# A change to a kernel

A Trainium2 kernel in Tile for eight cores. Each change is traced through the code before it is run; then its result is given, and at the end why.

## The inputs

From the reference program:

~~~python
D_MODEL = 1024
BATCH = 1
SEQ = 1024
DEPTH = 1
CHUNK = 64
N_MIXERS = 2
D_FF = 2816
N_Q_HEADS = 16
N_KV_HEADS = 4
HEAD_DIM = 64
GQA_GROUP = N_Q_HEADS // N_KV_HEADS
Q_DIM = N_Q_HEADS * HEAD_DIM
KV_DIM = N_KV_HEADS * HEAD_DIM
QKV_DIM = Q_DIM + 2 * KV_DIM
WINDOW = 128
WINDOW_CHUNKS = WINDOW // CHUNK
N_PREV_CHUNKS = WINDOW_CHUNKS - 1
KEY_SPAN = WINDOW_CHUNKS * CHUNK
EXPAND = 2
D_INNER = EXPAND * D_MODEL
SSM_HEAD_DIM = 64
SSM_HEADS = D_INNER // SSM_HEAD_DIM
SSM_GROUPS = 8
HEADS_PER_GROUP = SSM_HEADS // SSM_GROUPS
D_STATE = 128
CONV_WIDTH = 4
CONV_DIM = D_INNER + 2 * SSM_GROUPS * D_STATE
IN_PROJ_DIM = D_INNER + CONV_DIM + SSM_HEADS
DT_MIN = 0.001
DT_MAX = 0.1
NORM_EPS = 1e-6
kernel_name = "hybrid_swa_sink_mamba2_macaron"
~~~

The reference program's inputs, by name, type and shape, before any split over the cores:

~~~text
x: bfloat16 [1, 1024, 1024]
ffn1_norm: bfloat16 [1, 1024]
ffn1_w_gate: bfloat16 [1, 1024, 2816]
ffn1_w_up: bfloat16 [1, 1024, 2816]
ffn1_w_down: bfloat16 [1, 2816, 1024]
mix_norm: bfloat16 [1, 1024]
ffn2_norm: bfloat16 [1, 1024]
ffn2_w_gate: bfloat16 [1, 1024, 2816]
ffn2_w_up: bfloat16 [1, 1024, 2816]
ffn2_w_down: bfloat16 [1, 2816, 1024]
attn_w_qkv: bfloat16 [1, 1024, 1536]
attn_b_qkv: bfloat16 [1, 1536]
attn_sinks: bfloat16 [1, 16]
attn_w_o: bfloat16 [1, 1024, 1024]
attn_b_o: bfloat16 [1, 1024]
ssm_w_in: bfloat16 [0, 1024, 6176]
ssm_conv_w: bfloat16 [0, 4, 4096]
ssm_conv_b: bfloat16 [0, 4096]
ssm_dt_bias: bfloat16 [0, 32]
ssm_a_log: bfloat16 [0, 32]
ssm_d: bfloat16 [0, 32]
ssm_norm: bfloat16 [0, 2048]
ssm_w_out: bfloat16 [0, 2048, 1024]
final_norm: bfloat16 [1024]
~~~

## The kernel

This version passes the check below.

~~~python
import numpy as np
import concourse.bass as bass
from concourse import mybir
from concourse.libnrt import (
    PhysicalAddress,
    get_dma_mask_from_physical,
    logical_to_physical_core_id,
)
F32 = mybir.dt.float32
F16 = mybir.dt.float16
BF16 = mybir.dt.bfloat16
ALU = mybir.AluOpType
ACTF = mybir.ActivationFunctionType
AX = mybir.AxisListType
POOL = mybir.EngineType.Pool
ORDERED = {POOL, mybir.EngineType.SP, mybir.EngineType.PE, mybir.EngineType.DVE, mybir.EngineType.Activation}
P = 128
D = 1024
KT = 8
FS = 1408
CH = [256, 384, 384, 384]
CH0 = [0, 256, 640, 1024]
ASCALE = 1.0 / 16.0
def input_shard_spec():
    return {
        "ffn1_w_gate": (None, None, "hbm"),
        "ffn1_w_up": (None, None, "hbm"),
        "ffn1_w_down": (None, "hbm", None),
        "ffn2_w_gate": (None, None, "hbm"),
        "ffn2_w_up": (None, None, "hbm"),
        "ffn2_w_down": (None, "hbm", None),
        "attn_w_o": (None, "hbm", None),
        "attn_sinks": (None, "hbm"),
    }
def kernel(tc, ins, outs):
    nc = tc.nc
    out = outs[0]
    first_np = np.ones((8, P, 3), np.float32)
    first_np[:, :, 1] = 0.0
    first_np[0:2, :, 0] = 0.0
    first_np[0:2, :, 1] = 1.0
    first_np[0:2, 0:64, 2] = 0.5
    first_dram = nc.inline_tensor(first_np, name="first_chunk")
    ident_dram = nc.inline_tensor(np.eye(P, dtype=np.float16), name="ident16")
    from contextlib import ExitStack
    with ExitStack() as es:
        cst = es.enter_context(tc.sbuf_pool(name="cst", bufs=1))
        wp = es.enter_context(tc.sbuf_pool(name="wp", bufs=1))
        ap = es.enter_context(tc.sbuf_pool(name="ap", bufs=1))
        sp = es.enter_context(tc.sbuf_pool(name="sp", bufs=2))
        sgp = es.enter_context(tc.sbuf_pool(name="sgp", bufs=4))
        acc = es.enter_context(tc.psum_pool(name="acc", bufs=6))
        yps = es.enter_context(tc.psum_pool(name="yps", bufs=1))
        es.enter_context(tc.manual_schedule(engines=ORDERED))
        ident = cst.tile([P, P], F16, name="ident")
        rows1 = cst.tile([8, P], BF16, name="rows1")
        stream = []
        def after(d, other, reason):
            tc.add_manual_dep(
                d.ins, other.ins.name, mybir.DependencyInfo(mybir.DependencyClass.Sync, mybir.DependencyReason.DATA), reason=reason
            )
        held = []
        def release(n, gate=None):
            for i in range(min(n, len(held))):
                wload(*held.pop(0), gate=gate if i == 0 else None)
        def hold(dst, src, depth=3):
            held.append((dst, src, depth))
        def wload(dst, src, depth=3, gate=None):
            d = nc.sync.dma_start(out=dst, in_=src)
            if len(stream) >= depth:
                after(d, stream[-depth], "short weight queue")
            if gate is not None:
                after(d, gate, "the exchange goes first")
            stream.append(d)
        direct = wload
        pids = [nc.scalar.partition_id()]
        x_sb = [ap.tile([P, D], BF16, name=f"x{b}") for b in range(2)]
        def load_x(b, sl):
            q, pid = (nc.scalar, nc.sync)[b], pids[b]
            q.dma_start(out=x_sb[b][:, sl], in_=ins["x"][0][bass.ds((pid // 2) * P + b * 512, P), sl])
        H = [slice(0, 512), slice(512, 1024)]
        PIECES = [slice(0, 384), slice(384, 768), slice(768, 1024)]
        for sl in H:
            load_x(0, sl)
        nc.scalar.preload_act_table(ACTF.Exp)
        def load_gu(n, c, depth=3):
            wload = direct if n == 1 else hold
            wg = wp.tile([P, KT, CH[c]], BF16, name=f"wg_{n}_{c}", tag=f"wg{c}")
            wu = wp.tile([P, KT, CH[c]], BF16, name=f"wu_{n}_{c}", tag=f"wu{c}")
            ks = 4 if c == 0 else 2
            for k in range(0, KT, ks):
                for t, s in ((wg, "gate"), (wu, "up")):
                    src = ins[f"ffn{n}_w_{s}"][0].rearrange("(k p) f -> p k f", p=P)
                    wload(t[:, k : k + ks, :], src[:, k : k + ks, CH0[c] : CH0[c] + CH[c]], depth)
                    if n == 1 and c == 0 and k == 0 and s == "gate":
                        nc.sync.dma_start(out=ident[:], in_=ident_dram[:])
                        nc.sync.dma_start(out=rows1[:], in_=ins["ffn1_norm"][0].rearrange("(k p) -> k p", p=P))
                        pids.append(nc.sync.partition_id())
                if n == 1 and c == 0 and k == 0:
                    load_x(1, slice(0, 1024))
            return wg, wu
        def load_wd(n, depth=3):
            wload = direct if n == 1 else hold
            tiles = [wp.tile([P, 2 if f < 10 else 1, D], BF16, name=f"wd_{n}_{f}", tag=f"wd{f}") for f in range(0, 11, 2)]
            src = ins[f"ffn{n}_w_down"][0].rearrange("(k p) d -> p k d", p=P)
            for p, sl in enumerate(PIECES):
                for i, t in enumerate(tiles):
                    wload(t[:, :, sl], src[:, 2 * i : min(2 * i + 2, 11), sl], depth + (0, 0, 2)[p])
            return [tiles[f // 2][:, f % 2, :] for f in range(11)]
        gu1 = [load_gu(1, c, 5) for c in range(4)]
        wd1 = load_wd(1, 5)
        hb_s = pids[1] % 2
        wqkv = ins["attn_w_qkv"][0].rearrange("(k p) f -> p k f", p=P)
        wk = wp.tile([P, KT, P], BF16, name="wk")
        wv = wp.tile([P, KT, P], BF16, name="wv")
        wq = wp.tile([P, KT, 512], BF16, name="wq")
        wo = wp.tile([P, 4, D], BF16, name="wo")
        boB = cst.tile([P, D], BF16, name="boB")
        fnB = cst.tile([P, D], BF16, name="fnB")
        def load_k(k, gate=None):
            wload(wk[:, k : k + 4, :], wqkv[:, k : k + 4, bass.ds(hb_s * 128 + 1024, 128)], 7, gate)
        load_k(0)
        wosrc = ins["attn_w_o"][0].rearrange("(k p) d -> p k d", p=P)
        def load_attn(gate):
            for k in (0, 4):
                wload(wv[:, k : k + 4, :], wqkv[:, k : k + 4, bass.ds(hb_s * 128 + 1280, 128)], 4, gate=None if k else gate)
            for j in (0, 256):
                for k in (0, 4):
                    wload(wq[:, k : k + 4, j : j + 256], wqkv[:, k : k + 4, bass.ds(hb_s * 512 + j, 256)], 4)
            wload(boB[:], ins["attn_b_o"][:, :].to_broadcast([P, D]), 4)
            wload(wo[:, 0, :], wosrc[:, 0, :], 4)
        def load_wo(gate):
            for k in range(1, 4):
                wload(wo[:, k, :], wosrc[:, k, :], 4, gate=gate if k == 1 else None)
        def load_ffn2():
            gu = [load_gu(2, c) for c in range(4)]
            wd = load_wd(2)
            hold(fnB[:], ins["final_norm"][None, :].to_broadcast([P, D]))
            return gu, wd
        warm_w = cst.tile([P, 512], BF16, name="warm_w")
        nc.vector.memset(warm_w[:], 0.0)
        def keep_warm(n):
            wps = acc.tile([P, 512], F32, name="wps", tag="acc")
            for i in range(n):
                nc.tensor.matmul(wps[:], warm_w[:, 0:P], warm_w[:], start=True, stop=True)
        keep_warm(5)
        ident_b = cst.tile([P, P], BF16, name="ident_b")
        nc.vector.tensor_copy(ident_b[:], ident[:])
        mhalf = cst.tile([P, 1], F32, name="mhalf")
        nc.vector.memset(mhalf[:], -0.5)
        cols = cst.tile([P, 32], F32, name="cols")
        cols1 = cst.tile([P, 8], F32, name="cols1")
        cols_ps = acc.tile([P, 32], BF16, name="cols_ps", tag="acc")
        nc.tensor.transpose(cols_ps[:, 0:8], rows1[:], ident_b[0:8, 0:8])
        nc.vector.tensor_copy(cols1[:], cols_ps[:, 0:8])
        keep_warm(8)
        rows = cst.tile([32, P], BF16, name="rows")
        bvB = cst.tile([P, P], BF16, name="bvB")
        sinkB = cst.tile([P, 8], BF16, name="sinkB")
        first = cst.tile([P, 3], F32, name="first")
        k_own = cst.tile([P, 2, 64], F16, name="k_own")
        nsink = cst.tile([P, 2, 2, 2], F32, name="nsink")
        sinkf = cst.tile([P, 2, 2, 2], F32, name="sinkf")
        def load_consts():
            pid_g = nc.gpsimd.partition_id()
            hb_g = pid_g % 2
            bq = ins["attn_b_qkv"]
            nc.gpsimd.memset(rows[:], 0.0)
            nc.gpsimd.dma_start(out=rows[8:16, :], in_=ins["mix_norm"][0].rearrange("(k p) -> k p", p=P))
            nc.gpsimd.dma_start(out=rows[16:24, :], in_=ins["ffn2_norm"][0].rearrange("(k p) -> k p", p=P))
            nc.gpsimd.dma_start(out=rows[0:4, :], in_=bq[0][bass.ds(hb_g * 512, 512)].rearrange("(k p) -> k p", p=P))
            nc.gpsimd.dma_start(out=rows[4:5, :], in_=bq[:, bass.ds(hb_g * 128 + 1024, 128)])
            nc.gpsimd.dma_start(out=bvB[:], in_=bq[:, bass.ds(hb_g * 128 + 1280, 128)].to_broadcast([P, P]))
            nc.gpsimd.dma_start(out=sinkB[:], in_=ins["attn_sinks"][:, :].to_broadcast([P, 8]))
            nc.gpsimd.dma_start(out=first[:], in_=first_dram[bass.ds(pid_g, 1), :, :].rearrange("o p c -> (o p) c"))
        def prep_consts():
            cps = acc.tile([P, 32], BF16, name="cps", tag="acc")
            nc.tensor.transpose(cps[:, 0:24], rows[0:24, :], ident_b[0:24, 0:24])
            nc.vector.tensor_copy(cols[:, 0:24], cps[:, 0:24])
            for h in range(2):
                src = sinkB[:, 4 * h : 4 * h + 4].rearrange("p (j e) -> p e j", e=2)
                nc.vector.tensor_scalar(nsink[:, h], src, -1.0, None, op0=ALU.mult)
                nc.vector.tensor_copy(sinkf[:, h], src)
        def square_act(x, ss, add):
            junk = sp.tile([P, 512], F16, name="junk", tag="junk")
            nc.scalar.activation(junk[:, 0 : x.shape[-1]], x, ACTF.Square, scale=1.0 / 32.0, accum_out=ss)
            if add:
                nc.gpsimd.tensor_scalar(ss, ss, add, None, op0=ALU.add)
        def square_dve(x, ss, init):
            junk = sp.tile([P, 512], F16, name="junkv", tag="junkv")
            nc.vector.tensor_tensor_reduce(junk[:, 0 : x.shape[-1]], x, x, 1.0 / 1024.0, init, ALU.mult, ALU.add, ss)
        def rstd_of(ss):
            r = sp.tile([P, 1], F32, name="rstd", tag="rstd")
            nc.gpsimd.tensor_tensor(r[:], ss, mhalf[:], op=ALU.pow)
            return r
        KORD = [0, 1, 5, 2, 3, 4, 6, 7]
        def normalize(x_t, r):
            hn = sp.tile([P, D], F16, name="hn", tag="hn")
            nc.vector.tensor_scalar(hn[:, 0:256], x_t[:, 0:256], r[:], None, op0=ALU.mult)
            nc.vector.tensor_scalar(hn[:, 256:640], x_t[:, 256:640], r[:], None, op0=ALU.mult)
            nc.scalar.activation(hn[:, 640:1024], x_t[:, 640:1024], ACTF.Copy, scale=r[:])
            return hn
        def to_T(hn, wc, widx, dst, order=((0, 2), (5, 3), (2, 3))):
            for a, n in order:
                tp = acc.tile([P, n, P], F16, name="tp", tag="acc")
                for k in range(n):
                    nc.tensor.transpose(tp[:, k, :], hn[:, (a + k) * P : (a + k + 1) * P], ident[:])
                if a < 5:
                    nc.vector.tensor_tensor(
                        dst[:, a : a + n, :], tp[:], wc[:, widx + a : widx + a + n].unsqueeze(2).to_broadcast([P, n, P]), op=ALU.mult
                    )
                else:
                    for k in range(n):
                        nc.scalar.activation(dst[:, a + k, :], tp[:, k, :], ACTF.Copy, scale=wc[:, widx + a + k : widx + a + k + 1])
        CI = [(c, fi) for c in range(4) for fi in range(CH[c] // P)]
        def gate_up_mm(wgu, fs, hT, units=None, gu=None):
            n = len(fs)
            if gu is None:
                gu = acc.tile([P, 2, n, P], F32, name="gu", tag="acc")
            for j, i in units or [(j, i) for i in range(n) for j in range(2)]:
                c, fi = CI[fs[i]]
                for k in KORD:
                    nc.tensor.matmul(
                        gu[:, j, i, :], wgu[c][j][:, k, fi * P : (fi + 1) * P], hT[:, k, :], start=(k == KORD[0]), stop=(k == KORD[-1])
                    )
            return gu
        def silu(gu, n):
            th = sgp.tile([P, 2, P], F32, name="th", tag="th")
            nc.scalar.activation(th[:, 0:n], gu[:, 0], ACTF.Tanh, scale=0.5)
            vv = sgp.tile([P, 2, P], F32, name="vv", tag="vv")
            nc.vector.scalar_tensor_tensor(vv[:, 0:n], th[:, 0:n], 1.0, gu[:, 0], op0=ALU.add, op1=ALU.mult)
            return vv
        def times_up(gu, vv, fs, act):
            n = len(fs)
            nc.vector.scalar_tensor_tensor(act[:, fs[0] : fs[0] + n, :], gu[:, 1], 0.5 * ASCALE, vv[:, 0:n], op0=ALU.mult, op1=ALU.mult)
        def gate_up_act(gu, fs, act):
            times_up(gu, silu(gu, len(fs)), fs, act)
        def gate_up(wgu, fs, hT, act):
            gate_up_act(gate_up_mm(wgu, fs, hT), fs, act)
        def new_y(own_banks=True):
            if own_banks:
                return [yps.tile([P, 384], F32, name="y0", tag="y0"), yps.tile([P, 384], F32, name="y1", tag="y1"), None]
            return [None, None, None]
        def y_tile(y, i):
            if y[i] is None:
                y[i] = acc.tile([P, PIECES[i].stop - PIECES[i].start], F32, name=f"y{i}", tag="acc")
            return y[i]
        def down(y, i, act, wd, fs=range(11)):
            y_tile(y, i)
            for f in fs:
                nc.tensor.matmul(y[i][:], act[:, f, :], wd[f][:, PIECES[i]], start=(f == 0), stop=(f == 10))
        class Exchange:
            def __init__(self, key, y, base, mul):
                self.key, self.y, self.base, self.mul = key, y, base, mul
                self.ys = sp.tile([P, D], F16, name="ys", tag="ys")
                self.xr = sp.tile([P, D], F32, name="xr", tag="xr")
                self.xn = ap.tile([P, D], F32, name="xn%d%d" % key, tag="x%d%d" % (key[0] % 2, key[1]))
                self.ss = sp.tile([P, 3], F32, name="ss", tag="ss3")
            def evict(self, i, eng):
                sl = PIECES[i]
                if eng is nc.scalar:
                    return nc.scalar.activation(self.ys[:, sl], self.y[i][:], ACTF.Copy, scale=self.mul)
                return nc.vector.tensor_scalar(self.ys[:, sl], self.y[i][:], self.mul, None, op0=ALU.mult)
            def send(self, pieces=range(3)):
                dst = yrecv[self.key]
                for arm in arms():
                    pa = phys(arm, (arm.logical % 8) ^ 1)
                    for i in pieces:
                        sl = PIECES[i]
                        cc.remote_dma(
                            dst[:, sl],
                            self.ys[:, sl],
                            remote_sem=sem_y[self.key][i],
                            pid=pa.pnc,
                            routing_id=pa.rid,
                            dma_engine_mask=mask_of(arm, pa),
                        )
            def base_add(self, i):
                sl = PIECES[i]
                nc.vector.scalar_tensor_tensor(self.xr[:, sl], self.y[i][:], self.mul, self.base[:, sl], op0=ALU.mult, op1=ALU.add)
            def base_add_pool(self, i):
                sl = PIECES[i]
                nc.gpsimd.tensor_tensor(self.xr[:, sl], self.ys[:, sl], self.base[:, sl], op=ALU.add)
            def merge(self, i):
                sl = PIECES[i]
                dst = yrecv[self.key]
                cc.wait_inc(sem_y[self.key][i], 16, acquire=[dst[:, sl]])
                nc.vector.tensor_tensor(self.xn[:, sl], dst[:, sl], self.xr[:, sl], op=ALU.add)
            def square(self, i):
                sl, ss = PIECES[i], self.ss
                if i < 2:
                    square_act(self.xn[:, sl], ss[:, i : i + 1], (1e-6, None)[i])
                else:
                    square_dve(self.xn[:, sl], ss[:, 2:3], ss[:, 0:1])
            def first(self):
                self.evict(0, nc.scalar)
                self.base_add(0)
            def second(self, merge0=True):
                last = self.evict(1, nc.scalar)
                if merge0:
                    self.merge(0)
                self.base_add(1)
                return last
            def third(self):
                self.evict(2, nc.scalar)
                self.send()
                self.base_add(2)
            def rest(self, merge0=False):
                if merge0:
                    self.merge(0)
                self.square(0)
                for i in (1, 2):
                    self.merge(i)
                    self.square(i)
            def rstd(self):
                ss = self.ss
                nc.gpsimd.tensor_tensor(ss[:, 2:3], ss[:, 2:3], ss[:, 1:2], op=ALU.add)
                return rstd_of(ss[:, 2:3])
        MF = 0.5 / ASCALE
        hT1 = [ap.tile([P, KT, P], F16, name=f"hT1_{b}") for b in range(2)]
        act1 = [ap.tile([P, 11, P], F16, name=f"act1_{b}", tag=f"act{b}") for b in range(2)]
        ss = [sp.tile([P, 2], F32, name="ss", tag="ss") for b in range(2)]
        square_act(x_sb[0][:, 0:512], ss[0][:, 0:1], 1e-6)
        square_dve(x_sb[0][:, 512:1024], ss[0][:, 1:2], ss[0][:, 0:1])
        r0 = rstd_of(ss[0][:, 1:2])
        hn0 = normalize(x_sb[0], r0)
        square_act(x_sb[1][:, 0:512], ss[1][:, 0:1], 1e-6)
        to_T(hn0, cols1, 0, hT1[0], ((0, 2), (2, 3), (5, 3)))
        square_dve(x_sb[1][:, 512:1024], ss[1][:, 1:2], ss[1][:, 0:1])
        r1 = rstd_of(ss[1][:, 1:2])
        gus = [gate_up_mm(gu1, (0,), hT1[0])]
        hn1 = normalize(x_sb[1], r1)
        gus.append(gate_up_mm(gu1, (1,), hT1[0]))
        to_T(hn1, cols1, 0, hT1[1], ((0, 2), (2, 3), (5, 3)))
        for f in range(2):
            gate_up_act(gus[f], (f,), act1[0])
        load_consts()
        yrecv = {(s, b): ap.tile([P, D], F16, name=f"yr_{s}_{b}") for s in (1, 2, 3) for b in range(2)}
        hx_recv = [ap.tile([P, 2, P], F16, name=f"hx_recv{b}") for b in range(2)]
        hx_send = [ap.tile([P, 2, P], F16, name=f"hx_send{b}") for b in range(2)]
        gath = [ap.tile([P, 3, D], (BF16, F16)[b], name=f"gath{b}") for b in range(2)]
        gath_r = ap.tile([P, 3], F32, name="gath_r")
        for b in range(2):
            nc.gpsimd.memset(hx_send[b][0:64, 1, :], 0.0)
            nc.gpsimd.memset(gath[b][:], 0.0)
        nc.gpsimd.memset(gath_r[:], 0.0)
        cc = es.enter_context(
            tc.collective(
                replica_groups=[list(range(8))],
                shared_outs=[t[:] for t in yrecv.values()] + [h[:] for h in hx_recv] + [g[:] for g in gath] + [gath_r[:]],
                sems=24,
            )
        )
        sem_y = {k: cc.sems[3 * i : 3 * i + 3] for i, k in enumerate(yrecv)}
        sem_h = cc.sems[18:20]
        sem_g = [[cc.sems[20]] * 3, cc.sems[21:24]]
        def phys(arm, r):
            base = arm.logical - arm.logical % 8
            return PhysicalAddress.from_phys(logical_to_physical_core_id(base + r, arm.node_id_4, trn_type="TRN2"))
        def mask_of(arm, pa):
            return get_dma_mask_from_physical(arm.pa.phys, pa.phys)
        def mask8(arm, pa):
            m = mask_of(arm, pa)
            return sum(1 << i for i in [i for i in range(16) if m >> i & 1][:8])
        def arms():
            return tc.SwitchCoreId([POOL], n=512)
        def halo_send(b):
            for arm in arms():
                rk = arm.logical % 8
                pa = phys(arm, (rk + 2) % 8)
                m = mask8(arm, pa)
                if rk < 6:
                    cc.remote_dma(hx_recv[b][:], hx_send[b][:], remote_sem=sem_h[b], pid=pa.pnc, routing_id=pa.rid, dma_engine_mask=m)
                elif b == 0:
                    for o in range(2):
                        cc.remote_dma(hx_recv[o][:], hx_send[0][:], remote_sem=sem_h[o], pid=pa.pnc, routing_id=pa.rid, dma_engine_mask=m)
        qT = [ap.tile([P, 4, P], F16, name=f"qT{b}") for b in range(2)]
        kT = [ap.tile([P, 2, 192], F16, name=f"kT{b}") for b in range(2)]
        vP = [[ap.tile([P, P], F16, name=f"vP{b}{i}") for i in range(2)] for b in range(2)]
        hT2 = [ap.tile([P, KT, P], F16, name=f"hT2_{b}") for b in range(2)]
        def kv(b):
            h = hT2[b]
            kp = acc.tile([P, P], F32, name="kp", tag="acc")
            vp = acc.tile([P, P], F32, name="vp", tag="acc")
            for k in KORD:
                nc.tensor.matmul(kp[:], wk[:, k, :], h[:, k, :], start=(k == KORD[0]), stop=(k == KORD[-1]))
            for k in KORD:
                nc.tensor.matmul(vp[:], h[:, k, :], wv[:, k, :], start=(k == KORD[0]), stop=(k == KORD[-1]))
            lo, hi = slice(0, 64), slice(64, 128)
            nc.vector.tensor_scalar(kT[b][lo, 0, 64:192], kp[lo, :], cols[lo, 4:5], None, op0=ALU.add)
            nc.vector.tensor_scalar(kT[b][hi, 1, 64:192], kp[hi, :], cols[hi, 4:5], None, op0=ALU.add)
            nc.vector.tensor_copy(kT[b][hi, 0, 64:192], kT[b][lo, 0, 64:192])
            nc.vector.tensor_copy(kT[b][lo, 1, 64:192], kT[b][hi, 1, 64:192])
            nc.vector.tensor_tensor(hx_send[b][64:128, 1, :], vp[64:128, :], bvB[64:128, :], op=ALU.add)
            last = nc.vector.tensor_copy(hx_send[b][:, 0, :].rearrange("p (v t) -> p v t", v=2), kT[b][:, :, 128:192])
            halo_send(b)
            return vp, last
        def keep_own(b):
            if b == 0:
                nc.vector.tensor_scalar(k_own[:], kT[b][:, :, 64:128], first[:, 1:2], None, op0=ALU.mult)
        def v_pairs(b, vp):
            nc.vector.tensor_tensor(vP[b][1][:], vp[:], bvB[:], op=ALU.add)
            nc.vector.tensor_tensor(vP[b][0][64:128, :], vp[0:64, :], bvB[0:64, :], op=ALU.add)
        def q_proj(b, split=True, before_last=None):
            h = hT2[b]
            for jp in range(2):
                qp = acc.tile([P, 2, P], F32, name="qp", tag="acc")
                for j in range(2):
                    if jp + j == 2 and before_last is not None:
                        before_last()
                    for k in KORD:
                        nc.tensor.matmul(
                            qp[:, j, :], wq[:, k, (2 * jp + j) * P : (2 * jp + j + 1) * P], h[:, k, :], start=(k == KORD[0]), stop=(k == KORD[-1])
                        )
                for j in (2 * jp, 2 * jp + 1):
                    if jp == 0 or not split:
                        nc.scalar.activation(qT[b][:, j, :], qp[:, j - 2 * jp, :], ACTF.Identity, bias=cols[:, j : j + 1])
                    else:
                        nc.vector.tensor_scalar(qT[b][:, j, :], qp[:, j - 2, :], cols[:, j : j + 1], None, op0=ALU.add)
        def halo_k(b):
            cc.wait_inc(sem_h[b], 8, acquire=[hx_recv[b][:]])
            hk = hx_recv[b][:, 0, :].rearrange("p (v t) -> p v t", v=2)
            if b == 0:
                nc.vector.scalar_tensor_tensor(kT[b][:, :, 0:64], hk, first[:, 0:1], k_own[:], op0=ALU.mult, op1=ALU.add)
            else:
                nc.vector.tensor_copy(kT[b][:, :, 0:64], hk)
        def halo_v(b):
            if b == 0:
                nc.vector.tensor_scalar(vP[b][0][0:64, :], hx_recv[b][64:128, 1, :], first[64:128, 0:1], None, op0=ALU.mult)
            else:
                nc.vector.tensor_copy(vP[b][0][0:64, :], hx_recv[b][64:128, 1, :])
        def scores(b, h):
            sc = [acc.tile([P, 2, P], F32, name=f"sc{h}0", tag="acc"), yps.tile([P, 2, P], F32, name=f"sc{h}1", tag=f"y{h}")]
            for i in (1, 0):
                for e in range(2):
                    rs = slice(e * 64, e * 64 + 64)
                    for j in range(2):
                        nc.tensor.matmul(
                            sc[e][i * 64 : i * 64 + 64, j, :],
                            qT[b][rs, 2 * h + j, i * 64 : i * 64 + 64],
                            kT[b][rs, h, i * 64 : i * 64 + P],
                            start=True,
                            stop=True,
                        )
            return sc
        def softmax_tiles():
            pr = sp.tile([P, 2, 4, P], F16, name="pr", tag="pr")
            return [pr] + [sp.tile([P, 2, 4], F32, name=n, tag=n) for n in ("mx", "nm", "sm", "st", "ri")]
        def row_max(sc, sfx, h):
            pr, mx, nm, sm, st, ri = sfx
            sk = [t[:, h].rearrange("p e j -> p (e j)") for t in (nsink, sinkf)]
            for e in range(2):
                t = slice(2 * e, 2 * e + 2)
                nc.vector.tensor_reduce(mx[:, h, t], sc[e][:], axis=AX.X, op=ALU.max)
                nc.vector.scalar_tensor_tensor(nm[:, h, t], mx[:, h, t], -0.125, sk[0][:, t], op0=ALU.mult, op1=ALU.min)
            nc.vector.tensor_tensor(st[:, h], nm[:, h], sk[1], op=ALU.add)
        def exps(sc, sfx, h, ns=range(4)):
            pr, mx, nm, sm, st, ri = sfx
            for n in ns:
                nc.scalar.activation(
                    pr[:, h, n, :], sc[n // 2][:, n % 2, :], ACTF.Exp, bias=nm[:, h, n : n + 1], scale=0.125, accum_out=sm[:, h, n : n + 1]
                )
                if n == 1:
                    nc.scalar.activation(st[:, h], st[:, h], ACTF.Exp)
        def softmax_scale(sfx, h, b):
            pr, mx, nm, sm, st, ri = sfx
            if b == 0:
                nc.vector.scalar_tensor_tensor(ri[:, h], sm[:, h], first[:, 2:3], st[:, h], op0=ALU.mult, op1=ALU.add)
            else:
                nc.vector.tensor_tensor(ri[:, h], sm[:, h], st[:, h], op=ALU.add)
            nc.vector.reciprocal(ri[:, h], ri[:, h])
            for n in range(4):
                nc.vector.tensor_scalar(pr[:, h, n, :], pr[:, h, n, :], ri[:, h, n : n + 1], None, op0=ALU.mult)
        def p_transpose(pr, pt, h):
            for lo in (0, 2):
                pt_ps = acc.tile([P, 2, P], F16, name="pt_ps", tag="acc")
                for k in range(2):
                    nc.tensor.transpose(pt_ps[:, k, :], pr[:, h, lo + k, :], ident[:])
                if lo == 0 or h == 0:
                    nc.scalar.activation(pt[:, h, lo : lo + 2], pt_ps[:], ACTF.Copy)
                else:
                    nc.vector.tensor_copy(pt[:, h, 2:4], pt_ps[:])
        def pv(b, pt, h, oT):
            op = acc.tile([P, 2, P], F32, name="op", tag="acc")
            for e in range(2):
                for j in range(2):
                    for i in range(2):
                        nc.tensor.matmul(
                            op[e * 64 : e * 64 + 64, j, i * 64 : i * 64 + 64],
                            vP[b][i][:, h * 64 : h * 64 + 64],
                            pt[:, h, 2 * e + j, i * 64 : i * 64 + 64],
                            start=True,
                            stop=True,
                        )
            nc.scalar.activation(oT[:, 2 * h : 2 * h + 2], op[:], ACTF.Copy)
        def w_o(y, i, oT, h):
            y_tile(y, i)
            for j in (2 * h, 2 * h + 1):
                nc.tensor.matmul(y[i][:], oT[:, j, :], wo[:, j, PIECES[i]], start=(j == 0), stop=(j == 3))
        def add_bo(x):
            nc.gpsimd.tensor_tensor(x[:], x[:], boB[:], op=ALU.add)
        out_v = out[0].rearrange("(b g p) d -> b p g d", b=2, p=P)
        def final0(ex):
            xf = sp.tile([P, D], F32, name="xf", tag="xr")
            fo = ap.tile([P, D], BF16, name="fo0")
            for sl in PIECES:
                nc.vector.tensor_tensor(xf[:, sl], ex.xn[:, sl], fnB[:, sl], op=ALU.mult)
            r = ex.rstd()
            nc.vector.tensor_scalar(fo[:, 0:640], xf[:, 0:640], r[:], None, op0=ALU.mult)
            nc.scalar.activation(fo[:, 640:1024], xf[:, 640:1024], ACTF.Copy, scale=r[:])
            for arm in arms():
                rk = arm.logical % 8
                pa = phys(arm, 0)
                sl = H[rk % 2]
                if rk // 2 > 0:
                    cc.remote_dma(
                        gath[0][:, rk // 2 - 1, sl],
                        fo[:, sl],
                        remote_sem=sem_g[0][0],
                        pid=pa.pnc,
                        routing_id=pa.rid,
                        dma_engine_mask=mask8(arm, pa),
                    )
                if rk == 0:
                    cc.wait_inc(sem_g[0][0], 48, acquire=[gath[0][:]])
            nc.sync.dma_start(out=out_v[0][:, 0, :], in_=fo[:])
            nc.sync.dma_start(out=out_v[0][:, 1:4, :], in_=gath[0][:])
        xf1 = sp.tile([P, D], F16, name="xf1", tag="ys")
        def to_rank0(arm, dst, src):
            pa = phys(arm, 0)
            cc.remote_dma(
                dst,
                src,
                remote_sem=sem_g[1][arm.logical % 8 // 2 - 1],
                pid=pa.pnc,
                routing_id=pa.rid,
                dma_engine_mask=mask8(arm, pa),
            )
        def gain1(ex, i):
            sl = PIECES[i]
            nc.vector.tensor_tensor(xf1[:, sl], ex.xn[:, sl], fnB[:, sl], op=ALU.mult)
        def send_rows(half, pieces):
            for arm in arms():
                g = arm.logical % 8 // 2
                if g > 0 and arm.logical % 2 == half:
                    for i in pieces:
                        to_rank0(arm, gath[1][:, g - 1, PIECES[i]], xf1[:, PIECES[i]])
        def final1(r):
            fo = ap.tile([P, 4, D], BF16, name="fo1")
            for arm in arms():
                g = arm.logical % 8 // 2
                if g > 0 and arm.logical % 2 == 0:
                    to_rank0(arm, gath_r[:, g - 1 : g], r[:])
                if arm.logical % 8 == 0:
                    for i in range(3):
                        cc.wait_inc(sem_g[1][i], 32, acquire=[gath[1][:, i, :], gath_r[:, i : i + 1]])
            nc.vector.tensor_scalar(fo[:, 0, 0:640], xf1[:, 0:640], r[:], None, op0=ALU.mult)
            nc.scalar.activation(fo[:, 0, 640:1024], xf1[:, 640:1024], ACTF.Copy, scale=r[:])
            nc.sync.dma_start(out=out_v[1][:, 0, :], in_=fo[:, 0, :])
            for g in range(1, 4):
                nc.vector.tensor_scalar(fo[:, g, 0:800], gath[1][:, g - 1, 0:800], gath_r[:, g - 1 : g], None, op0=ALU.mult)
                nc.scalar.activation(fo[:, g, 800:1024], gath[1][:, g - 1, 800:1024], ACTF.Copy, scale=gath_r[:, g - 1 : g])
                nc.sync.dma_start(out=out_v[1][:, g, :], in_=fo[:, g, :])
        def g1(b, *fs):
            gate_up(gu1, fs, hT1[b], act1[b])
        g1(1, 0, 1)
        g1(0, 2, 3)
        g1(0, 4)
        g1(1, 2)
        g1(0, 5, 6)
        prep_consts()
        g1(1, 3)
        g1(0, 7, 8)
        g1(0, 9)
        g1(0, 10)
        y = new_y()
        ex = Exchange((1, 0), y, x_sb[0], MF)
        down(y, 0, act1[0], wd1)
        ex.first()
        ex.send((0,))
        gu4 = gate_up_mm(gu1, (4,), hT1[1], [(0, 0)])
        down(y, 1, act1[0], wd1)
        load_k(4, ex.evict(1, nc.scalar))
        ex.send((1,))
        ex.base_add(1)
        ex.merge(0)
        down(y, 2, act1[0], wd1)
        last = ex.evict(2, nc.scalar)
        ex.send((2,))
        load_attn(last)
        ex.square(0)
        ex.base_add(2)
        ex.merge(1)
        ex.square(1)
        ex.merge(2)
        ex.square(2)
        gate_up_mm(gu1, (4,), hT1[1], [(1, 0)], gu4)
        gu56 = gate_up_mm(gu1, (5, 6), hT1[1])
        r = ex.rstd()
        vv56 = silu(gu56, 2)
        hn = normalize(ex.xn, r)
        gu78 = gate_up_mm(gu1, (7, 8), hT1[1], [(0, 0), (1, 0)])
        to_T(hn, cols, 8, hT2[0])
        gate_up_act(gu4, (4,), act1[1])
        times_up(gu56, vv56, (5, 6), act1[1])
        gate_up_mm(gu1, (7, 8), hT1[1], [(0, 1)], gu78)
        x1 = [ex.xn, None]
        vp, last = kv(0)
        load_wo(last)
        gu2, wd2 = load_ffn2()
        release(8)
        keep_own(0)
        q_proj(0, False)
        gate_up_mm(gu1, (7, 8), hT1[1], [(1, 1)], gu78)
        v_pairs(0, vp)
        halo_k(0)
        halo_v(0)
        add_bo(x1[0])
        sfx = softmax_tiles()
        sc0 = scores(0, 0)
        row_max(sc0, sfx, 0)
        sc1 = scores(0, 1)
        row_max(sc1, sfx, 1)
        exps(sc0, sfx, 0)
        gu9x = gate_up_mm(gu1, (9, 10), hT1[1], [(0, 0), (1, 0), (0, 1)])
        softmax_scale(sfx, 0, 0)
        exps(sc1, sfx, 1)
        softmax_scale(sfx, 1, 0)
        vv78 = silu(gu78, 2)
        y = new_y()
        ex11 = Exchange((1, 1), y, x_sb[1], MF)
        down(y, 0, act1[1], wd1, range(0, 7))
        pt = sp.tile([P, 2, 4, P], F16, name="pt", tag="pt")
        oT = sp.tile([P, 4, P], F16, name="oT", tag="oT")
        p_transpose(sfx[0], pt, 0)
        gate_up_mm(gu1, (9, 10), hT1[1], [(1, 1)], gu9x)
        pv(0, pt, 0, oT)
        p_transpose(sfx[0], pt, 1)
        y2 = new_y(False)
        ex20 = Exchange((2, 0), y2, x1[0], 1.0)
        times_up(gu78, vv78, (7, 8), act1[1])
        gate_up_act(gu9x, (9, 10), act1[1])
        w_o(y2, 0, oT, 0)
        pv(0, pt, 1, oT)
        w_o(y2, 1, oT, 0)
        w_o(y2, 2, oT, 0)
        w_o(y2, 0, oT, 1)
        release(99, ex20.evict(0, nc.scalar))
        w_o(y2, 1, oT, 1)
        ex20.evict(1, nc.scalar)
        w_o(y2, 2, oT, 1)
        ex20.evict(2, nc.scalar)
        ex20.send()
        ex20.base_add_pool(2)
        ex20.base_add(0)
        ex20.base_add(1)
        down(y, 0, act1[1], wd1, range(7, 11))
        ex11.evict(0, nc.scalar)
        ex11.send((0,))
        down(y, 1, act1[1], wd1)
        for i in range(3):
            ex20.merge(i)
            ex20.square(i)
        r = ex20.rstd()
        ex11.evict(1, nc.scalar)
        ex11.send((1,))
        hn = normalize(ex20.xn, r)
        ex11.base_add_pool(0)
        ex11.base_add_pool(1)
        down(y, 2, act1[1], wd1)
        ex11.evict(2, nc.scalar)
        ex11.send((2,))
        hT3 = [ap.tile([P, KT, P], F16, name=f"hT3_{b}", tag=f"hT2_{b}") for b in range(2)]
        act2 = [ap.tile([P, 11, P], F16, name=f"act2_{b}", tag=f"act{b}") for b in range(2)]
        to_T(hn, cols, 16, hT3[0])
        ex11.base_add(2)
        def g2(b, *fs):
            gate_up(gu2, fs, hT3[b], act2[b])
        for i in range(3):
            ex11.merge(i)
            ex11.square(i)
        gu01 = gate_up_mm(gu2, (0, 1), hT3[0])
        r = ex11.rstd()
        hn = normalize(ex11.xn, r)
        gate_up_act(gu01, (0, 1), act2[0])
        x1[1] = ex11.xn
        gu23 = gate_up_mm(gu2, (2, 3), hT3[0], [(0, 0), (1, 0), (0, 1)])
        to_T(hn, cols, 8, hT2[1])
        gate_up_mm(gu2, (2, 3), hT3[0], [(1, 1)], gu23)
        gate_up_act(gu23, (2, 3), act2[0])
        gu4 = gate_up_mm(gu2, (4,), hT3[0])
        vp, _ = kv(1)
        gate_up_act(gu4, (4,), act2[0])
        gu5 = gate_up_mm(gu2, (5,), hT3[0])
        gate_up_act(gu5, (5,), act2[0])
        q_proj(1, False)
        v_pairs(1, vp)
        halo_k(1)
        halo_v(1)
        add_bo(x1[1])
        sfx = softmax_tiles()
        sc0 = scores(1, 0)
        row_max(sc0, sfx, 0)
        sc1 = scores(1, 1)
        row_max(sc1, sfx, 1)
        exps(sc0, sfx, 0)
        gu67 = gate_up_mm(gu2, (6, 7), hT3[0])
        softmax_scale(sfx, 0, 1)
        exps(sc1, sfx, 1)
        gu8 = gate_up_mm(gu2, (8,), hT3[0])
        softmax_scale(sfx, 1, 1)
        y = new_y()
        ex30 = Exchange((3, 0), y, ex20.xn, MF)
        down(y, 0, act2[0], wd2, range(0, 3))
        pt = sp.tile([P, 2, 4, P], F16, name="pt", tag="pt")
        oT = sp.tile([P, 4, P], F16, name="oT", tag="oT")
        p_transpose(sfx[0], pt, 0)
        down(y, 0, act2[0], wd2, range(3, 6))
        pv(1, pt, 0, oT)
        p_transpose(sfx[0], pt, 1)
        gate_up_act(gu67, (6, 7), act2[0])
        gate_up_act(gu8, (8,), act2[0])
        y2 = new_y(False)
        ex21 = Exchange((2, 1), y2, x1[1], 1.0)
        w_o(y2, 0, oT, 0)
        pv(1, pt, 1, oT)
        w_o(y2, 1, oT, 0)
        w_o(y2, 2, oT, 0)
        w_o(y2, 0, oT, 1)
        ex21.evict(0, nc.scalar)
        w_o(y2, 1, oT, 1)
        ex21.evict(1, nc.scalar)
        w_o(y2, 2, oT, 1)
        ex21.evict(2, nc.scalar)
        ex21.send()
        gu9 = gate_up_mm(gu2, (9,), hT3[0])
        ex21.base_add_pool(2)
        ex21.base_add(0)
        ex21.base_add(1)
        gate_up_act(gu9, (9,), act2[0])
        gu10 = gate_up_mm(gu2, (10,), hT3[0])
        for i in range(3):
            ex21.merge(i)
            ex21.square(i)
        gate_up_act(gu10, (10,), act2[0])
        r = ex21.rstd()
        down(y, 0, act2[0], wd2, range(6, 10))
        down(y, 1, act2[0], wd2, range(10))
        down(y, 0, act2[0], wd2, (10,))
        down(y, 1, act2[0], wd2, (10,))
        hn = normalize(ex21.xn, r)
        ex30.evict(0, nc.scalar)
        ex30.send((0,))
        ex30.base_add(0)
        down(y, 2, act2[0], wd2, range(4))
        to_T(hn, cols, 16, hT3[1])
        down(y, 2, act2[0], wd2, range(4, 11))
        ex30.evict(1, nc.scalar)
        ex30.base_add(1)
        ex30.evict(2, nc.scalar)
        ex30.send((1, 2))
        ex30.base_add(2)
        g2(1, 0, 1)
        for i in range(3):
            ex30.merge(i)
            ex30.square(i)
        g2(1, 2, 3)
        final0(ex30)
        g2(1, 4, 5)
        g2(1, 6, 7)
        g2(1, 8, 9)
        g2(1, 10)
        y = new_y()
        ex31 = Exchange((3, 1), y, ex21.xn, MF)
        down(y, 0, act2[1], wd2)
        ex31.first()
        ex31.send((0,))
        down(y, 1, act2[1], wd2)
        ex31.merge(0)
        ex31.evict(1, nc.scalar)
        ex31.send((1,))
        ex31.base_add(1)
        down(y, 2, act2[1], wd2)
        gain1(ex31, 0)
        ex31.evict(2, nc.scalar)
        ex31.send((2,))
        ex31.square(0)
        send_rows(0, (0,))
        ex31.merge(1)
        ex31.square(1)
        ex31.base_add(2)
        gain1(ex31, 1)
        ex31.merge(2)
        ex31.square(2)
        gain1(ex31, 2)
        send_rows(1, (1, 2))
        final1(ex31.rstd())
~~~

## The check

Each version is built for the chip and then run in the instruction-level simulator with its race detector on. The run must end, and the outputs must be finite and agree with the reference within bounds. A version can fail by a data race, a semaphore race, a deadlock, NaN or inf, wrong values, a read of memory that it has not written, or a refusal by the build. The simulator fills memory that was never written with NaN and refuses most reads of bytes that still belong to an earlier tile. Tile gives a tile its slot at its first write; tiles of one tag take their slots in the order in which the code first writes them, while other ready work may be reordered; a deadlock over slots is found when the kernel is built. The race detector takes semaphore waits and drains, with what follows from them, as order. Queue order serves between TensorE's matmuls and transposes, except in the row-tile case below; on another engine it does not order a compute instruction's write after an earlier compute instruction's read, whatever the distance. It also counts as data races, when nothing orders them, two engines on one PSUM bank and 32-partition quadrant, reads included; two matmuls from different row tiles of one tiling mode into one bank and quadrant; and two Pool instructions in which different Q7 cores both read or both write the same 16 partitions, the cores being counted from each operand's start partition. A wait on an engine's compute instruction covers its earlier compute instructions. Most reads of SBUF or PSUM bytes last written under another tensor's name are refused, padding included.

## Change 1, to the kernel above

~~~diff
--- before.py
+++ after.py
@@ -181,17 +181,15 @@
                 src = sinkB[:, 4 * h : 4 * h + 4].rearrange("p (j e) -> p e j", e=2)
                 nc.vector.tensor_scalar(nsink[:, h], src, -1.0, None, op0=ALU.mult)
                 nc.vector.tensor_copy(sinkf[:, h], src)
-        def square_act(x, ss, add):
+        def square_act(x, ss):
             junk = sp.tile([P, 512], F16, name="junk", tag="junk")
             nc.scalar.activation(junk[:, 0 : x.shape[-1]], x, ACTF.Square, scale=1.0 / 32.0, accum_out=ss)
-            if add:
-                nc.gpsimd.tensor_scalar(ss, ss, add, None, op0=ALU.add)
         def square_dve(x, ss, init):
             junk = sp.tile([P, 512], F16, name="junkv", tag="junkv")
             nc.vector.tensor_tensor_reduce(junk[:, 0 : x.shape[-1]], x, x, 1.0 / 1024.0, init, ALU.mult, ALU.add, ss)
-        def rstd_of(ss):
+        def rstd_of(ssa, ssb):
             r = sp.tile([P, 1], F32, name="rstd", tag="rstd")
-            nc.gpsimd.tensor_tensor(r[:], ss, mhalf[:], op=ALU.pow)
+            nc.gpsimd.tensor_scalar(r[:], ssa, ssb, -0.5, op0=ALU.add, op1=ALU.pow)
             return r
         KORD = [0, 1, 5, 2, 3, 4, 6, 7]
         def normalize(x_t, r):
@@ -224,9 +222,12 @@
                         gu[:, j, i, :], wgu[c][j][:, k, fi * P : (fi + 1) * P], hT[:, k, :], start=(k == KORD[0]), stop=(k == KORD[-1])
                     )
             return gu
-        def silu(gu, n):
+        def tanh(gu, n):
             th = sgp.tile([P, 2, P], F32, name="th", tag="th")
             nc.scalar.activation(th[:, 0:n], gu[:, 0], ACTF.Tanh, scale=0.5)
+            return th
+        def silu(gu, n, th=None):
+            th = tanh(gu, n) if th is None else th
             vv = sgp.tile([P, 2, P], F32, name="vv", tag="vv")
             nc.vector.scalar_tensor_tensor(vv[:, 0:n], th[:, 0:n], 1.0, gu[:, 0], op0=ALU.add, op1=ALU.mult)
             return vv
@@ -289,7 +290,9 @@
             def square(self, i):
                 sl, ss = PIECES[i], self.ss
                 if i < 2:
-                    square_act(self.xn[:, sl], ss[:, i : i + 1], (1e-6, None)[i])
+                    square_act(self.xn[:, sl], ss[:, i : i + 1])
+                    if i == 0:
+                        nc.gpsimd.tensor_scalar(ss[:, 0:1], ss[:, 0:1], 1e-6, None, op0=ALU.add)
                 else:
                     square_dve(self.xn[:, sl], ss[:, 2:3], ss[:, 0:1])
             def first(self):
@@ -313,21 +316,19 @@
                     self.merge(i)
                     self.square(i)
             def rstd(self):
-                ss = self.ss
-                nc.gpsimd.tensor_tensor(ss[:, 2:3], ss[:, 2:3], ss[:, 1:2], op=ALU.add)
-                return rstd_of(ss[:, 2:3])
+                return rstd_of(self.ss[:, 2:3], self.ss[:, 1:2])
         MF = 0.5 / ASCALE
         hT1 = [ap.tile([P, KT, P], F16, name=f"hT1_{b}") for b in range(2)]
         act1 = [ap.tile([P, 11, P], F16, name=f"act1_{b}", tag=f"act{b}") for b in range(2)]
         ss = [sp.tile([P, 2], F32, name="ss", tag="ss") for b in range(2)]
-        square_act(x_sb[0][:, 0:512], ss[0][:, 0:1], 1e-6)
-        square_dve(x_sb[0][:, 512:1024], ss[0][:, 1:2], ss[0][:, 0:1])
-        r0 = rstd_of(ss[0][:, 1:2])
+        square_act(x_sb[0][:, 0:512], ss[0][:, 0:1])
+        square_dve(x_sb[0][:, 512:1024], ss[0][:, 1:2], 1e-6)
+        r0 = rstd_of(ss[0][:, 1:2], ss[0][:, 0:1])
         hn0 = normalize(x_sb[0], r0)
-        square_act(x_sb[1][:, 0:512], ss[1][:, 0:1], 1e-6)
+        square_act(x_sb[1][:, 0:512], ss[1][:, 0:1])
         to_T(hn0, cols1, 0, hT1[0], ((0, 2), (2, 3), (5, 3)))
-        square_dve(x_sb[1][:, 512:1024], ss[1][:, 1:2], ss[1][:, 0:1])
-        r1 = rstd_of(ss[1][:, 1:2])
+        square_dve(x_sb[1][:, 512:1024], ss[1][:, 1:2], 1e-6)
+        r1 = rstd_of(ss[1][:, 1:2], ss[1][:, 0:1])
         gus = [gate_up_mm(gu1, (0,), hT1[0])]
         hn1 = normalize(x_sb[1], r1)
         gus.append(gate_up_mm(gu1, (1,), hT1[0]))
@@ -595,50 +596,50 @@
         ex.merge(2)
         ex.square(2)
         gate_up_mm(gu1, (4,), hT1[1], [(1, 0)], gu4)
+        gate_up_act(gu4, (4,), act1[1])
         gu56 = gate_up_mm(gu1, (5, 6), hT1[1])
         r = ex.rstd()
-        vv56 = silu(gu56, 2)
+        th56 = tanh(gu56, 2)
         hn = normalize(ex.xn, r)
         gu78 = gate_up_mm(gu1, (7, 8), hT1[1], [(0, 0), (1, 0)])
         to_T(hn, cols, 8, hT2[0])
-        gate_up_act(gu4, (4,), act1[1])
-        times_up(gu56, vv56, (5, 6), act1[1])
+        times_up(gu56, silu(gu56, 2, th56), (5, 6), act1[1])
         gate_up_mm(gu1, (7, 8), hT1[1], [(0, 1)], gu78)
         x1 = [ex.xn, None]
         vp, last = kv(0)
         load_wo(last)
         gu2, wd2 = load_ffn2()
         release(8)
+        gate_up_mm(gu1, (7, 8), hT1[1], [(1, 1)], gu78)
         keep_own(0)
+        gate_up_act(gu78, (7, 8), act1[1])
         q_proj(0, False)
-        gate_up_mm(gu1, (7, 8), hT1[1], [(1, 1)], gu78)
-        v_pairs(0, vp)
         halo_k(0)
-        halo_v(0)
         add_bo(x1[0])
         sfx = softmax_tiles()
         sc0 = scores(0, 0)
         row_max(sc0, sfx, 0)
+        gu9x = gate_up_mm(gu1, (9, 10), hT1[1], [(0, 0), (1, 0)])
         sc1 = scores(0, 1)
         row_max(sc1, sfx, 1)
         exps(sc0, sfx, 0)
-        gu9x = gate_up_mm(gu1, (9, 10), hT1[1], [(0, 0), (1, 0), (0, 1)])
+        v_pairs(0, vp)
+        halo_v(0)
+        gate_up_mm(gu1, (9, 10), hT1[1], [(0, 1), (1, 1)], gu9x)
         softmax_scale(sfx, 0, 0)
         exps(sc1, sfx, 1)
         softmax_scale(sfx, 1, 0)
-        vv78 = silu(gu78, 2)
         y = new_y()
         ex11 = Exchange((1, 1), y, x_sb[1], MF)
         down(y, 0, act1[1], wd1, range(0, 7))
         pt = sp.tile([P, 2, 4, P], F16, name="pt", tag="pt")
         oT = sp.tile([P, 4, P], F16, name="oT", tag="oT")
         p_transpose(sfx[0], pt, 0)
-        gate_up_mm(gu1, (9, 10), hT1[1], [(1, 1)], gu9x)
+        down(y, 0, act1[1], wd1, range(7, 9))
         pv(0, pt, 0, oT)
         p_transpose(sfx[0], pt, 1)
         y2 = new_y(False)
         ex20 = Exchange((2, 0), y2, x1[0], 1.0)
-        times_up(gu78, vv78, (7, 8), act1[1])
         gate_up_act(gu9x, (9, 10), act1[1])
         w_o(y2, 0, oT, 0)
         pv(0, pt, 1, oT)
@@ -654,7 +655,7 @@
         ex20.base_add_pool(2)
         ex20.base_add(0)
         ex20.base_add(1)
-        down(y, 0, act1[1], wd1, range(7, 11))
+        down(y, 0, act1[1], wd1, range(9, 11))
         ex11.evict(0, nc.scalar)
         ex11.send((0,))
         down(y, 1, act1[1], wd1)
~~~

### Trace

1. The diff, hunk by hunk.
   - `square_act` loses `add` and its Pool add; `rstd_of(ssa, ssb)` is one Pool `tensor_scalar` with add then pow, and `mhalf` loses its only reader.
   - `silu` splits into `tanh` (tag `th`) and the remainder (tag `vv`), with an optional `th`.
   - `Exchange.square` issues the Pool `1e-6` add itself for piece 0.
   - `Exchange.rstd` passes `ss[:, 2:3]` and `ss[:, 1:2]`.
   - The startup squares put 1e-6 into the `square_dve` init.
   - `gate_up_act(gu4…)` moves before `gu56`; the `vv56` work moves after `to_T`.
   - `gu78` `[(1, 1)]` moves before `keep_own`, and its activation before `q_proj`; `v_pairs` and `halo_v` move after `exps(sc0…)`.
   - `gu9x` splits into `[(0, 0), (1, 0)]` before `sc1` and `[(0, 1), (1, 1)]` later.
   - `down(y, 0, …)` on `act1[1]` splits into ranges 0..6, 7..8 and 9..10.

2. Does every caller match the new signatures? `square_act` is called at startup twice and in `square`, each with two arguments. `rstd_of` is called at startup twice and in `rstd`, each with two. `silu(gu, len(fs))` keeps its default. All names resolve.

3. Is the sum of squares still right? At startup, column 0 is the sum of the first 512 squares over 1024, because the ACT scale is 1/32 before squaring. Column 1 is 1e-6 plus the second half over 1024. Then `nc.gpsimd.tensor_scalar(r[:], ssa, ssb, -0.5, op0=ALU.add, op1=ALU.pow)` gives (col1 + col0)^-0.5. In an exchange, column 0 is s0 + 1e-6, column 1 is s1, and column 2 is s2 seeded with column 0. The result is (s0 + s1 + s2 + 1e-6)^-0.5. Epsilon enters once in each, so the values are unchanged up to rounding.

4. Are the operands legal? The Pool instruction reads SBUF only: `ssa` as [P, 1], `ssb` as a [P, 1] F32 pointer scalar, and an immediate. Pool `pow` and Pool `tensor_scalar` each occur in the kernel above. The float init in `tensor_tensor_reduce` stands where an AP stood, beside a scale that was already an immediate; the Trainium skill's Vector page says that a scalar operand may be an immediate or a per-partition [P, 1] operand. All operands start at partition 0, so the Q7 cores match.

5. Who writes `ss` before the Pool reads it? At startup ACT writes column 0 by `accum_out` and DVE writes column 1; the Pool read depends on both, and Tile derives both waits from the two APs. DVE no longer waits for ACT there. What did that wait protect? The ACT scratch is tag `junk`, the DVE scratch is `junkv`, and the columns are separate bytes, so nothing else relied on it. In an exchange the Pool's in-place add follows the ACT write and precedes `square_dve`, which reads column 0. `rstd` no longer writes column 2; its single read is the tile's last access, so the next `ss3` tenant waits on it.

6. Does `th56` survive until its use? Tag `th` has 4 slots. The order of first writes is `gu4`, `gu56`, `gu78`, `gu9x`. `th56` is read by DVE after `to_T`, before the `gu78` one is written in code order. No fifth tile arrives while it is live. `gu56` also stays live until `times_up`, which the bank count below includes.

7. Can the six `acc` banks deadlock? Live tiles in code order:
   - At `gu56`, `y[2]` was last read by `base_add(2)` and `gu4` by its `times_up`, both earlier in code. Live: gu56.
   - At `gu78`: gu56, gu78. During `to_T` one `tp` at a time is added, or three if the readers lag: five at most, and their readers do not wait on later PE work.
   - At `kv(0)`: gu78, kp, vp. After its activation `gu78` frees; vp stays for `v_pairs`.
   - `q_proj`: two `qp` with vp; three.
   - `scores(0, 0)`: vp, sc00. `gu9x`: vp, sc00, gu9x. `scores(0, 1)`: vp, sc00, gu9x, sc10, which is four, the peak here.
   - `exps(sc0)` frees sc00, `v_pairs` frees vp, `exps(sc1)` frees sc10.
   - `p_transpose`: gu9x with two `pt_ps`; `op` next; the `gu9x` activation frees it before the first `w_o`.
   - Three `y2` tiles plus one `op`: four.
   The limit of six is never met by tiles whose last reader lies later in the code.

8. Do the `yps` banks cycle? sc01 takes tag `y0` and sc11 takes `y1` after the first exchange's evictions and base adds. `down(y, 0, …, range(0, 7))` writes the new `y0` after `exps(sc0…)`, its last reader. `down(y, 1…)` follows `exps(sc1…)`. The tags are released in order.

9. Does the split accumulation lose partial sums? The Trainium skill's PSUM page states that a `first_mm` clears the written bits of its whole bank on the quadrants it touches. For `gu9x`, [P, 2, 2, P] F32 is 2048 bytes, one bank; groups (0,0) and (1,0) each run through `KORD` to `stop` before (0,1) and (1,1) start, so only finished data sees its bits cleared. `gu78` is the same, in the sequence (0,0),(1,0),(0,1),(1,1). For `y0`, `start` holds at f = 0 only and `stop` at f = 10; the interleaved `pv`, transposes and `w_o` write other banks. The 0..6, 7..8, 9..10 trips cover all eleven.

10. Is each `act1[1]` slice written before its matmul? f 0..3 come from `g1`; f 4 from the earlier `gate_up_act(gu4…)`; f 5, 6 from `times_up(gu56, …)`; f 7, 8 from `gate_up_act(gu78…)` before `q_proj`. All precede `range(0, 7)` and `range(7, 9)`. f 9, 10 come from `gate_up_act(gu9x…)`, which stands before `range(9, 11)`. No stale slice is read.

11. Do `v_pairs` and `halo_v` come late for anything? Their only readers are the `pv` matmuls, which stand after both. `halo_v` reads `hx_recv[0]`, acquired by the `wait_inc` in `halo_k`, which still stands before it. Each receive buffer is filled once, so a later read meets no second remote write. vp's bank stays held until `v_pairs`. `keep_own` still precedes `halo_k`, which reads `k_own`.

12. Can the engines or cores wait in a ring? On PE, `gu78` (1,1) needs only `hT1[1]` and weights. `halo_send(0)` keeps its place on Pool ahead of `halo_k`'s wait, so every core sends before it waits. DVE reaches `halo_k` after `gu78`'s activation, which needs only earlier PE and ACT work. ACT runs tanh of `gu78`, then the `qp` copies, matching PE order. No ring forms.

13. Are weight tiles overwritten early? `release(8)` refills the c0 tiles and half of c1; their last ffn1 use is `gu4` (1,0), earlier. The c2 and c3 tiles are refilled by `release(99, …)`, coded after both `gu9x` parts. `wd` refills wait on the `down` calls as Tile tracks them.

14. Do PSUM engines collide? The score matmuls use row halves 0 and 64, but `e` selects a separate bank for each. The inserted `gu9x` has its own bank and full rows. Readers and PE writes of one tile are serialised by Tile.

15. Weighing: no fault was reached. The riskiest new access is the early `gu9x` bank held across `scores(0, 1)` while vp is still live; the count of four in step 7 closes it. The remaining doubt is the builder's acceptance of the fused Pool add and pow and of the float init. The forecast is a pass.

Verdict before the run: it passes the check (chance of passing: 88 in 100).

### Result

The version was refused by the build.

~~~text
AssertionError: tensor_scalar on nc.gpsimd: op0=add and op1=pow must each be one of bypass, add, subtract, mult, max, min, is_equal, is_gt, is_ge, is_le, is_lt, the Pool engine's TENSOR_SCALAR op set (neuron-cc: NCC_IXCG966 "Instruction engine check failed (Pool)"; a bit-vector op pair is a Vector-engine-only form there, NCC_IBIR766). not_equal and the bit-vector ops run on nc.vector.tensor_scalar; divide, pow, mod and abs_max on neither engine's tensor_scalar
~~~

## Trying a fix

The message refuses a Pool `tensor_scalar` with op0=add and op1=pow: pow is outside the Pool set that it lists, and neither engine's `tensor_scalar` takes it. The change set this off in `rstd_of` with `nc.gpsimd.tensor_scalar(r[:], ssa, ssb, -0.5, op0=ALU.add, op1=ALU.pow)`. Step 4 inferred the form from two separate precedents: pow in a Pool `tensor_tensor` against `mhalf`, and add in a Pool `tensor_scalar`. A repair has to supply (ssa + ssb)^-0.5 through legal forms. Adding into `r` and then raising `r` to `mhalf` inside `rstd_of` serves both startup calls and `Exchange.rstd`, and keeps the new signature and the unchained startup squares. The other changed Pool `tensor_scalar`, in `square`, has add alone and is legal.

~~~diff
--- before.py
+++ after.py
@@ -190,5 +190,6 @@
         def rstd_of(ssa, ssb):
             r = sp.tile([P, 1], F32, name="rstd", tag="rstd")
-            nc.gpsimd.tensor_scalar(r[:], ssa, ssb, -0.5, op0=ALU.add, op1=ALU.pow)
+            nc.gpsimd.tensor_tensor(r[:], ssa, ssb, op=ALU.add)
+            nc.gpsimd.tensor_tensor(r[:], r[:], mhalf[:], op=ALU.pow)
             return r
         KORD = [0, 1, 5, 2, 3, 4, 6, 7]
~~~

Both Pool instructions now use forms that the passing kernel had, and `mhalf` is still allocated and filled. The add writes `r` in place of column 2; Tile orders the pow behind it, and all operands start at partition 0. No tile is added, so the recounted peak of four `acc` banks near `scores(0, 1)` stands. The remaining risk is a fault that the early refusal hid, mainly the float init of `tensor_tensor_reduce` or the moved PE work. Chance of passing: 88 in 100.

The patched version passed the check.

The pass confirms that the two Pool `tensor_tensor` forms are accepted, and that the float init and the moved PE work hold in the simulator; the patched version was not run on a chip. For the check, the patch cures the fault and keeps the values. It gives up only the fusing of add and pow. The sum could also go in place into the statistics tile, as `Exchange.rstd` had it, with the same at startup.

## Why change 1 failed

The rule comes from the build's message: what counts is the pair of engine and instruction form, and both ops of a `tensor_scalar` on Pool must lie in that form's own set. Before the change these lines were safe because the power was the `op` of a two-tensor instruction with its exponent read from a column, and every Pool `tensor_scalar` had `ALU.add` alone.

On a chip. The build refuses this version, so no program exists and nothing reaches a chip.

The trace in hindsight. Step 4 went wrong. Its "Pool `pow` and Pool `tensor_scalar` each occur in the kernel above" joins two facts about different instructions, and neither shows that the one may be an op of the other. The old `rstd_of` gave a sign: it kept a column of -0.5, `mhalf`, and a two-tensor instruction where a scalar exponent would have been shorter. Step 15 named the fused add and pow, beside the float init, as the remaining doubt, yet left the forecast at a pass.

Of the two doubts only the first was a fault. The patched version, which differs only in `rstd_of`, was built and passed with the float init and with the bank order that steps 7 and 8 cleared.

To carry over. When a change fuses two ops into one instruction, check each op against what that engine accepts in that instruction form. The same op in a `tensor_tensor` on Pool does not license it in a Pool `tensor_scalar`.
